# A change to a kernel

A Trainium2 kernel in raw Bass. Each change is traced through the code before it is run; then its result is given, and at the end why.

## The inputs

From the reference program:

~~~python
D_MODEL = 1024
BATCH = 1
SEQ = 128
DEPTH = 1
DEC_BATCH = 1
DEC_SEQ = 512
PAST_LEN = 256
GRID_W = 64
CONV_WIDTH = 512
CONV_K = 3
NA_HEADS = 8
NA_HEAD_DIM = 64
NA_WIDTH = NA_HEADS * NA_HEAD_DIM
WIN_H = 8
WIN_W = 16
COL_BLOCK = 16
COL_BAND = 32
PEER_HEADS = 8
PEER_KEY_DIM = 256
N_KEYS = 128
N_EXPERTS = N_KEYS * N_KEYS
PEER_TOPK = 16
PEER_BLOCK = 128
LN_EPS = 1e-5
NEG_INF = -1e30
ALPHA = (2 * DEPTH) ** 0.25
BETA = (8 * DEPTH) ** -0.25
IN_COLS = 3 * CONV_WIDTH + 3 * NA_WIDTH + 2 * D_MODEL
IN_SPLITS = (CONV_WIDTH, 2 * CONV_WIDTH, 3 * CONV_WIDTH,
             3 * CONV_WIDTH + NA_WIDTH, 3 * CONV_WIDTH + 2 * NA_WIDTH,
             3 * CONV_WIDTH + 3 * NA_WIDTH, 3 * CONV_WIDTH + 3 * NA_WIDTH + D_MODEL)
kernel_name = "hybrid_flow_shortconv_natten_peer_step"
_drawn_inputs = setup_inputs
def setup_inputs(seed: int = 0) -> dict:
    key = jax.random.key(seed)
    ks = jax.random.split(key, 24)
    def nrm(k, shape, s):
        return jax.random.normal(k, shape, jnp.float32) * s
    cache_shape = (DEC_BATCH, DEPTH, PAST_LEN, NA_HEADS, NA_HEAD_DIM)
    return {
        'x_prompt': nrm(ks[0], (BATCH, SEQ, D_MODEL), 1.0),
        'x_sample': nrm(ks[1], (DEC_BATCH, DEC_SEQ, D_MODEL), 1.0),
        'cache_k': nrm(ks[2], cache_shape, 1.0),
        'cache_v': nrm(ks[3], cache_shape, 1.0),
        'c': nrm(ks[4], (DEC_BATCH, D_MODEL), 1.0),
        'c_ctx': nrm(ks[5], (D_MODEL,), 1.0),
        'w_ada': nrm(ks[6], (DEPTH, D_MODEL, 6 * D_MODEL), 0.5 * D_MODEL ** -0.5),
        'b_ada': nrm(ks[7], (DEPTH, 6 * D_MODEL), 0.02),
        'w_in': nrm(ks[8], (DEPTH, D_MODEL, IN_COLS), D_MODEL ** -0.5),
        'conv_w': nrm(ks[9], (DEPTH, CONV_K, CONV_WIDTH), CONV_K ** -0.5),
        'w_conv_out': nrm(ks[10], (DEPTH, CONV_WIDTH, D_MODEL), CONV_WIDTH ** -0.5),
        'w_na_out': nrm(ks[11], (DEPTH, NA_WIDTH, D_MODEL), NA_WIDTH ** -0.5),
        'rpb': nrm(ks[12], (DEPTH, NA_HEADS, 2 * WIN_H - 1, 2 * WIN_W - 1), 0.1),
        'w_o': nrm(ks[13], (DEPTH, D_MODEL, D_MODEL), BETA * D_MODEL ** -0.5),
        'ln1_g': 1.0 + nrm(ks[14], (DEPTH, D_MODEL), 0.02),
        'ln1_b': nrm(ks[15], (DEPTH, D_MODEL), 0.02),
        'w_query': nrm(ks[16], (DEPTH, D_MODEL, PEER_HEADS * PEER_KEY_DIM), D_MODEL ** -0.5),
        'sub_keys': nrm(ks[17], (DEPTH, PEER_HEADS, 2, N_KEYS, PEER_KEY_DIM // 2), (PEER_KEY_DIM // 2) ** -0.5),
        'expert_u': nrm(ks[18], (DEPTH, N_EXPERTS, D_MODEL), D_MODEL ** -0.5),
        'expert_v': nrm(ks[19], (DEPTH, N_EXPERTS, D_MODEL), BETA),
        'ln2_g': 1.0 + nrm(ks[20], (DEPTH, D_MODEL), 0.02),
        'ln2_b': nrm(ks[21], (DEPTH, D_MODEL), 0.02),
    }
def setup_inputs(seed=0):
    import zlib
    import numpy as np
    out = dict(_drawn_inputs(seed))
    spreads = {}
    factors = {'cache_k': 7.762, 'cache_v': 6.773, 'rpb': 64.0, 'ln2_g': 8.702, 'ln2_b': 8.108}
    for name, (base, spread) in spreads.items():
        noise = np.random.default_rng([zlib.crc32(name.encode()), seed]).standard_normal(out[name].shape)
        drawn = base * np.exp(spread * noise) if base else spread * noise
        out[name] = __import__('jax').numpy.asarray(drawn.astype(out[name].dtype))
    for name, factor in factors.items():
        out[name] = (out[name] * factor).astype(out[name].dtype)
    return out
~~~

## The kernel

This version passes the check below. Parts that the changes do not touch are left out, as marked.

~~~python
from contextlib import ExitStack
import numpy as np
import concourse.bass as bass
from concourse import mybir
ALU = mybir.AluOpType
ACT = mybir.ActivationFunctionType
AX = mybir.AxisListType.X
F32 = mybir.dt.float32
U32 = mybir.dt.uint32
P = 128
D = 1024
KD = D // P
CTX, LAT = 128, 512
NT = CTX + LAT
TILES = NT // P
SECTIONS = ((0, CTX), (CTX, LAT))
GRID_W, ROWS = 64, 8
PAST = 256
HEADS, HD = 8, 64
WIN_W, COL_BLOCK, COL_BAND = 16, 16, 32
WIDE = COL_BLOCK + COL_BAND
BLOCKS = GRID_W // COL_BLOCK
RPB_H, RPB_W = 15, 31
PEER_HEADS, TOPK, NKEYS = 8, 16, 128
# ... lines 25 to 28 left out
GROUP = 8
# ... lines 30 to 35 left out
HALF = 512
MERGE = ("gconv", "gna", "branch")
# ... lines 38 to 41 left out
ORDER = (0, 1, 3, 4, 2)
TURN = {e: n for n, e in enumerate(ORDER)}
ENDING = (0, 1, 2, 3, 4)
DENSE = (3, 4)
GATHERED = 3
DTOK = len(DENSE) * P
KEYHALF = NKEYS // 2
STREAM = 2 * NKEYS
RING = 4
BATCH = 8
# ... lines 52 to 80 left out
PROJ = (0, 2, 1, 5, 3, 4)
ADA_AFTER = ((), (4,), (5,), (6,), (7,), ())
LATE_ADA, LAST_ADA = (8, 9), (10, 11)
WHOLE, CONV_IN = (5, 3, 4), (0, 2, 1)
PROJ_AT = tuple(range(6)) + tuple(6 + 4 * n for n in range(4))
PROJ_CTX, PROJ_QKV = 6, PROJ_AT[-1]
PIECE_AFTER = {0: 1, 1: 2, 2: 3, 4: 4, 5: 5, 6: 6, 8: 7, 9: 8, 10: 9, 12: 10, 13: 11}
CONV_AFTER = {2: 0, 6: 1, 10: 2, 14: 3}
# ... lines 89 to 94 stand in the diff
    out = [("ctx", b, 0, 0) for b in range(2)]
    out += [("lat", hp, j, par) for hp in range(HEADS // 2) for j in range(BLOCKS) for par in range(2)]
# ... lines 97 to 105 left out
def backbone(nc, x_prompt, x_sample, xT, ck_T, cache_v, c_T, w_ada, b_ada, w_in, convw_T, w_branch,
# ... lines 107 to 109 left out
    mods_d = nc.dram_tensor("mods_d", (2, 6 * D), F32, kind="Internal").ap()
    x1_d = nc.dram_tensor("x1_d", (NT, D), F32, kind="Internal").ap()
    u2_d = nc.dram_tensor("u2_d", (NT, D), F32, kind="Internal").ap()
    def rows(prompt, sample, e):
        return prompt[0] if e == 0 else sample[0, (e - 1) * P:e * P, :]
    with ExitStack() as ctx:
        def sem(name):
            return ctx.enter_context(nc.semaphore(name))
        arena = ctx.enter_context(nc.sbuf_tensor("arena", [P, 53184], F32))
        psum = ctx.enter_context(nc.psum_tensor("psum", [P, 8 * HALF], F32))
        def bank(b, n=1):
            return psum[:, b * HALF:(b + n) * HALF]
# ... lines 122 to 131 left out
        W, W_FLAT, W_PARTS = [[at(o, *shape) for o in W_AT] for shape in ((KD, HALF), (KD * HALF,), (4, KD * P))]
        UR = [at(12288 + 1024 * i, D) for i in range(GROUP)]
        UT = at(20480, KD, NT)
        Aq, Bk, Cy = at(25600, 4, NT), at(28160, 4, NT), at(30720, 4, NT)
        YNA = [at(33280, 4, CTX), at(33792, 4, LAT)]
        CT = at(33792, 4, CTX)
        VB = at(35840, 2 * BLOCKS, HALF)
        MODS = at(35840, 6 * D)[0:2, :]
        CK = at(39936, 4, PAST)
        CV = at(40960, 2, HALF)
        WB = at(41984, HEADS, ROWS, WIDE)
        SK = at(45056, 2 * PEER_HEADS, NKEYS)
        XC, CG = [[at(4096 * i + o, HALF) for i in range(2)] for o in (3072, 3584)]
        V = [at(17408, 1, HALF), at(33792, TILES - 1, HALF)]
        KTOK = at(17920, HALF)
        S = [[at(12288 + HALF * i, HALF) for i in range(2)], [at(8192 + HALF * i, HALF) for i in range(4)]]
        PT = [[at(13312 + HALF * i, HALF) for i in range(2)], [at(10240 + HALF * i, HALF) for i in range(4)]]
        PRM = [[at(12288 + 1024 * i, D) for i in range(5)],
               [at(35840 + 1024 * i, D) for i in range(5)]]
        XB = [at(17408, D), at(43008, D)]
# ... lines 152 to 154 left out
        H = at(25600, KEYHALF, DTOK)
        RINGS = [at(8192 + 1024 * i, D) for i in range(RING)]
        XR = [at(18432, D)] + [at(40960 + 1024 * (e % 2), D) for e in range(1, TILES)]
        U2 = [at(19456, D)] + [at(29696 + 1024 * (e % 2), D) for e in range(1, TILES)]
# ... lines 159 to 162 left out
        U2B = [at(47104, D), at(44032, D), at(47104, D)]
# ... lines 164 to 167 left out
        HOT_I = [at(8192, BATCH, NKEYS), UT[:, :, 4 * P:5 * P]]
# ... lines 169 to 180 left out
        LEFT = keep(HEADS, ROWS, COL_BAND)
        IDN = keep(P)
        IDXF = keep(2 * PEER_HEADS * TOPK)
        EID, GATE, DOTS = [keep(HK).bitcast(U32)], [keep(HK)], [keep(HK)]
        RIGHT_LOW = at(small[0], HEADS // 2, ROWS, COL_BAND)
# ... lines 186 to 190 left out
        MODT, CONVW, MASK, IOTA = keep(16, 2), keep(4, 3), keep(3, COL_BAND), keep(NKEYS)
# ... lines 192 to 202 left out
        UPPER_UT, UPPER_PARTS, PART = 32, 40, 3072
        PARTS_AT = 41984
# ... lines 205 to 212 left out
        def bias_of(h, j):
            if j == 0:
                own = LEFT[:, h, :, :]
            elif j < BLOCKS - 1:
                off = BAND_START[j] - j * COL_BLOCK + COL_BLOCK
                own = WB[:, h, :, off:off + COL_BAND]
            elif h < HEADS // 2:
                own = RIGHT_LOW[:, h, :, :]
# ... lines 221 to 223 left out
            return own.rearrange("p (a r) c -> p a r c", a=2)
        w_land = [sem(f"w_land{i}") for i in range(WSLOTS + 1)]
        part_land = [[sem(f"{kind}_land{c}") for c in range(4)] for kind in MERGE]
        consts_in, x_in, bias_in, ctx_in = sem("consts_in"), sem("x_in"), sem("bias_in"), sem("ctx_in")
        bada_in, keys_in = sem("bada_in"), sem("keys_in")
        cond_in, ada_out, ada_summed = sem("cond_in"), sem("ada_out"), sem("ada_summed")
        silu_step, ada_done, mod_added, modt_done, modt_ready = (
            sem("silu_step"), sem("ada_done"), sem("mod_added"), sem("modt_done"), sem("modt_ready"))
        u_ready, mods_out = sem("u_ready"), sem("mods_out")
        proj_done, proj_out, conv_step = sem("proj_done"), sem("proj_out"), sem("conv_step")
        kt_done, kt_out, cache_out, band_in = sem("kt_done"), sem("kt_out"), sem("cache_out"), sem("band_in")
        sc_done, s_scaled, win_step, max_done, exp_done = (
            sem("sc_done"), sem("s_scaled"), sem("win_step"), sem("max_done"), sem("exp_done"))
        bias_masked, prob_done = sem("bias_masked"), sem("prob_done")
        recip_done, norm_done, pt_done, pt_out, pv_done, po_out = (
            sem("recip_done"), sem("norm_done"), sem("pt_done"), sem("pt_out"), sem("pv_done"), sem("po_out"))
        gates_done, merge_done, sig_out, merge_step = (
            sem("gates_done"), sem("merge_done"), sem("sig_out"), sem("merge_step"))
        prm_in = [sem("prm_in0"), sem("prm_in1")]
        xb_in = sem("xb_in")
        store_out = [sem("store_out0"), sem("store_out1")]
        wo_done, ln_step, sqrt_done, ut_done, ut_out = (
# ... lines 246 to 252 stand in the diff
        gelu_done, weighed = sem("gelu_done"), sem("weighed")
        fin_step, fsqrt_done = sem("fin_step"), sem("fsqrt_done")
        y_out = sem("y_out")
        ctx_u2_in, late_u2_in = sem("ctx_u2_in"), sem("late_u2_in")
        ring_in, ring_out = [sem(f"ring_in{i}") for i in range(RING)], sem("ring_out")
        dgelu_out, spread_done, spread_out = sem("dgelu_out"), sem("spread_done"), sem("spread_out")
        hot_i, hot_j, dense_done = sem("hot_i"), sem("hot_j"), sem("dense_done")
        gated, placed = sem("gated"), sem("placed")
        product, ranks_set = sem("product"), sem("ranks_set")
        zero_set, rank_done, rank_out = sem("zero_set"), sem("rank_done"), sem("rank_out")
        cols_ready, summed = sem("cols_ready"), sem("summed")
        sum_land = u_land + [sem(f"sum_land{i}") for i in range(1, RING)]
        loads = weight_loads()
        slot_of, before, last, counts, landed = {}, {}, {}, [0] * (WSLOTS + 1), {}
# ... lines 267 to 276 left out
        def freed_by(key):
# ... lines 278 to 286 left out
            if kind == "out":
                return wo_done, 1 if key[1] == 0 else TILES
# ... lines 289 to 305 left out
        def pt_buf(n):
            return PT[0][n] if n < 2 else PT[1][n % 4]
# ... lines 308 to 315 stand in the diff
            for dst, src in zip(PRM2[s], (mods_d[s:s + 1, 5 * D:6 * D], ln2_g[0:1, :], ln2_b[0:1, :])):
                eng.dma_start(dst, src.partition_broadcast(P)).then_inc(prm2_in, 16)
# ... lines 318 to 321 left out
        def landings():
# ... lines 323 to 325 left out
            fetched += [("sum", 1, q, sum_slot(q)) for q in range(ROUND * GATE_ROUNDS)]
            fetched += [("score", 2, k, k % GROUP) for k in range(first, HK)]
            fetched += [("sum", 1, q, sum_slot(q)) for q in range(ROUND * GATE_ROUNDS, HK)]
# ... lines 329 to 338 left out
        def _(sp):
            sp.wait_ge(cond_in, 48)
            for key in loads:
                if key == ("conv", 1, 1):
                    sp.wait_ge(proj_out, PROJ_AT[6 + 1])
                    sp.wait_ge(mods_out, 32)
# ... lines 345 to 353 left out
                dst, done = W_FLAT[slot_of[key]], w_land[slot_of[key]]
                if key[0] in MERGE and key[2] == 1:
                    if key[0] == "gconv":
                        for c in range(4):
                            sp.wait_ge(gates_done, 8 * key[1] + c + 1)
                            part = slice(c * KD * P, (c + 1) * KD * P)
                            for i, block in ((0, 6), (1, 8)):
                                own = W_PARTS[slot_of[MERGE[i], key[1], 1]]
                                sp.dma_start(own[:, c, :], w_in[block + 1, :, part]).then_inc(part_land[i][c], 16)
                            sp.wait_ge(merge_done, 8 * key[1] + c + 1)
                            own = W_PARTS[slot_of["branch", key[1], 1]]
                            sp.dma_start(own[:, c, :], w_branch[1, :, part]).then_inc(part_land[2][c], 16)
                    continue
                if before[key]:
                    sp.wait_ge(*freed_by(before[key]))
                kind = key[0]
                if kind == "ada":
                    sp.dma_start(dst, w_ada[key[1]]).then_inc(done, 16)
                elif kind == "in":
                    sp.dma_start(dst, w_in[key[2]]).then_inc(done, 16)
                elif kind == "conv":
                    part = slice(key[2] * KD * P, (key[2] + 1) * KD * P)
                    for i, block in enumerate(CONV_IN):
                        sp.dma_start(W_PARTS[slot_of[key]][:, i, :], w_in[block, :, part]).then_inc(done, 16)
                elif kind in ("gconv", "gna"):
                    i = MERGE.index(kind)
                    if key[1] == 0:
                        sp.dma_start(dst, w_in[6 + 2 * i]).then_inc(done, 16)
                    else:
                        early = slice(0, 3 * KD * P)
                        sp.dma_start(dst[:, early], w_in[6 + 2 * i, :, early]).then_inc(done, 16)
                        sp.wait_ge(conv_step, 14 + CONV_OPS * (3 + i))
                        sp.dma_start(dst[:, 3 * KD * P:], w_in[6 + 2 * i, :, 3 * KD * P:]).then_inc(part_land[i][3], 16)
                elif kind == "branch":
                    sp.dma_start(dst, w_branch[key[2]]).then_inc(done, 16)
                elif kind == "out":
                    sp.dma_start(dst, w_o[key[2]]).then_inc(done, 16)
                else:
                    sp.dma_start(dst, w_query[key[2]]).then_inc(done, 16)
# ... lines 393 to 401 stand in the diff
                    sp.wait_ge(q_done, 4 * TILES)
                    all_stored(sp)
                if n == 2 * RING:
                    sp.wait_ge(mods_out, 32)
                    load_x1(sp, 0)
                    load_norm(sp, 0)
                if n == STORE_AT:
                    store_y(0)
                if n == NKEYS:
                    sp.wait_ge(placed, BATCHES)
                if n == NKEYS + 1:
                    sp.wait_ge(summed, GATE_ROUNDS)
                if n >= RING:
                    sp.wait_ge(ring_out, n - RING + 1)
# ... lines 416 to 419 left out
                sp.dma_start(RINGS[n % RING], src).then_inc(ring_in[n % RING], 16)
            for e in ENDING[1:]:
                store_y(e)
            sp.wait_ge(y_out, 16 * TILES)
            sp.wait_ge(cache_out, 32)
        @block.gpsimd
        def _(pool):
            pool.dma_start(MODS, b_ada[0:1, :].partition_broadcast(2)).then_inc(bada_in, 16)
            pool.wait_ge(cond_in, 48)
            for k in range(KD):
                pool.dma_start(UT[:, k, :], xT[k * P:(k + 1) * P, :]).then_inc(x_in, 16)
# ... lines 431 to 437 left out
            def mask_bias(out, h0, h1, j):
                off = BAND_START[j] - j * COL_BLOCK + COL_BLOCK
                mask = MASK[:, MASK_OF[j]:MASK_OF[j] + 1, :].unsqueeze(1).to_broadcast([P, h1 - h0, ROWS, COL_BAND])
                pool.tensor_tensor(out, WB[:, h0:h1, :, off:off + COL_BAND], mask, ALU.add).then_inc(bias_masked, 1)
            pool.wait_ge(kt_out, 1)
            pool.dma_start(new_k[0, 0].rearrange("t h d -> t (h d)"), KTOK).then_inc(cache_out, 16)
            pool.wait_ge(mod_added, mod_adds(9) + 1)
            pool.dma_start(mods_d[:, 0:5 * D], MODS[:, 0:5 * D]).then_inc(mods_out, 16)
            pool.wait_ge(mods_out, 16)
            for c in range(4):
                pool.dma_start(CK[:, c, :], ck_T[c * P:(c + 1) * P, :]).then_inc(ctx_in, 16)
            def fetch_row(table, number, slot, land):
                pool.indirect_dma_start(slot, None, table[0], bass.IndirectOffsetOnAxis(ap=number, axis=0)).then_inc(land, 16)
            def fetch(table, numbers, slots, lands, b0):
# ... lines 452 to 491 left out
            def last_values():
                pool.wait_ge(summed, ROUNDS)
                for k in range(BESIDE, HK):
                    pool.wait_ge(v_free, HK + k - 7)
                    pool.wait_ge(ring_out, NKEYS + 1 + PACED_FROM + PACE * (k - BESIDE) // (HK - BESIDE))
                    if k // GROUP % 2 == 0:
# ... lines 498 to 505 stand in the diff
                    fetch_row(expert_v, EID[0][:, k:k + 1], UR[k % GROUP], v_land[k % GROUP])
                pool.wait_ge(v_free, HK + GROUP)
# ... lines 508 to 512 left out
            pool.wait_ge(mod_added, mod_adds(11))
            pool.dma_start(mods_d[:, 5 * D:6 * D], MODS[:, 5 * D:6 * D]).then_inc(mods_out, 16)
# ... lines 515 to 522 left out
            for i, half in enumerate(RIGHT_HIGH):
                h0 = HEADS // 2 + 2 * i
                for h in (h0, h0 + 1):
                    raw = WB[:, h, :, 0:COL_BAND].rearrange("p (a r) c -> p a r c", a=2)
                    mask = MASK[:, 2:3, :].unsqueeze(1).to_broadcast([P, 2, ROWS // 2, COL_BAND])
                    pool.tensor_tensor(bias_of(h, BLOCKS - 1), raw, mask, ALU.add).then_inc(bias_masked, 1)
# ... lines 529 to 532 left out
            pool.wait_ge(store_out[0], 32)
            pool.dma_start(U2B[0], u2_d[0:P, :]).then_inc(ctx_u2_in, 16)
# ... lines 535 to 537 left out
                fetch_row(expert_u, EID[0][:, k:k + 1], UR[k % GROUP], u_land[k % GROUP])
            first_values()
# ... lines 540 to 545 stand in the diff
            for k in range(GROUP * SCORED_GROUPS, GROUP * SCORED_GROUPS + GROUP):
                pool.wait_ge(summed, LAST_SUM[k % GROUP] + 1)
# ... lines 548 to 552 left out
        def _(pe):
            def ada(g):
                w = weights(pe, ("ada", g))
                if g >= LATE_ADA[0] + 2:
                    pe.wait_ge(mod_added, mod_adds(g - 2))
# ... lines 558 to 564 left out
            def ada_sum(g):
                pe.wait_ge(ada_out, g + 1)
                if g >= 2:
                    pe.wait_ge(mod_added, mod_adds(g - 2))
                pe.matmul(sum_bank(g)[0:2, :], SEL, PARTS4[g % 2], start=True, stop=True).then_inc(ada_summed, 1)
            def project(s, n):
# ... lines 571 to 575 left out
                if s == 0:
# ... lines 577 to 579 left out
                    for c in range(1 if values else 4):
                        for k in range(KD):
# ... lines 582 to 585 left out
                            else:
                                own = w[:, k, c, :] if g in CONV_IN else w[:, k, c * P:(c + 1) * P]
# ... lines 588 to 602 left out
            def project_piece(m):
                c, i = divmod(m, len(CONV_IN))
                weights(pe, ("conv", 1, c))
                own = W_PARTS[slot_of["conv", 1, c]][:, i, :].rearrange("p (k n) -> p k n", n=P)
# ... lines 607 to 785 left out
            def value_half(n, d):
                own = H[:, n, d * P:(d + 1) * P] if n < KEYHALF else upper(n - KEYHALF, 1)[:, d, :]
# ... lines 788 to 798 left out
            def section(s):
                t0, n_tok = SECTIONS[s]
                tok = slice(t0, t0 + n_tok)
                for hf in range(2):
                    for c in range(4):
# ... lines 804 to 807 left out
                        for k in range(KD):
                            pe.matmul(bank(0)[:, 0:n_tok], wc[:, k, :], UT[:, k, tok], start=k == 0, stop=k == KD - 1)
                        wn = merge_weights(pe, "gna", s, hf, c)
                        for k in range(KD):
                            mm = pe.matmul(bank(1)[:, 0:n_tok], wn[:, k, :], UT[:, k, tok], start=k == 0,
                                           stop=k == KD - 1)
                        mm.then_inc(gates_done, 1)
                        if d >= 1:
                            pe.wait_ge(merge_step, 2 * d - 1)
# ... lines 817 to 821 left out
                        for k in range(4):
                            mm = pe.matmul(bank(3)[:, 0:n_tok], wb[:, 4 + k, :], YNA[s][:, k, :], start=k == 0,
# ... lines 824 to 842 stand in the diff
                            mm = pe.matmul(bank(2 * (e % 2) + hf), MT[s][:, k, loc], w[:, k, :], start=k == 0,
                                           stop=k == KD - 1)
                    mm.then_inc(wo_done, 1)
                    if e > tiles[0]:
                        turn_u2(e - 1)
                if s == 0:
                    for g in LAST_ADA:
                        ada(g)
                    turn_u2(0)
# ... lines 852 to 858 stand in the diff
                    if i >= 2:
                        if i >= 6:
# ... lines 861 to 867 left out
                for i in range(4 * tiles[0], 4 * tiles[-1] + 4):
                    e, qg = ORDER[i // 4], i % 4
                    w = weights(pe, ("query", s, qg))
                    pe.wait_ge(ut_out, e + 1)
                    if i >= 2:
                        pe.wait_ge(q_out, i - 1)
                    for c in range(4):
                        for k in range(KD):
                            mm = pe.matmul(bank(i % 2)[:, c * P:(c + 1) * P], w[:, k, c * P:(c + 1) * P],
                                           UT[:, k, e * P:(e + 1) * P], start=k == 0, stop=k == KD - 1)
                    mm.then_inc(q_done, 1)
                    if i == 4:
                        turn_u2(tiles[-1])
                    if i > 4 * tiles[0]:
                        key_scores(i - 1)
                key_scores(4 * tiles[-1] + 3)
# ... lines 884 to 907 left out
        def _(act):
# ... lines 909 to 919 left out
            for i in range(PROJ_CTX):
# ... lines 921 to 926 left out
                if PROJ[i] == 5:
                    dst, src = V[0][:, 0, :], bank(i % 2)
                else:
                    dst = {0: Aq, 2: Bk, 1: Cy, 3: Aq, 4: Bk}[PROJ[i]][:, :, 0:CTX]
                    src = bank(i % 2).rearrange("p (c t) -> p c t", t=P)
                act.activation(dst, src, ACT.Copy).then_inc(proj_out, 1)
            def take_projection():
                for i in range(PROJ_CTX, PROJ_QKV):
# ... lines 935 to 937 left out
                    if WHOLE[n] == 5:
                        dst = V[1][:, c, :]
                    else:
                        dst = {3: Aq, 4: Bk}[WHOLE[n]][:, c, CTX:NT]
                    if WHOLE[n] == 3:
                        dst = dst.rearrange("p (j r c) -> p r j c", j=BLOCKS, r=ROWS)
# ... lines 944 to 947 left out
            def take_piece(m):
# ... lines 949 to 952 left out
                dst = (XC[c % 2], CG[c % 2], Cy[:, c, CTX:NT])[i]
# ... lines 954 to 956 left out
            def scale(n):
# ... lines 958 to 960 left out
                if UNITS[n][0] == "ctx":
                    dst, src = s_buf(n), bank(n)
                else:
                    dst, src = s_buf(n)[:, PAST:HALF], unit_bank(6, n)
# ... lines 965 to 977 left out
            def take_out(n):
# ... lines 979 to 983 left out
                if kind == "ctx":
                    own = slice(HD * a, HD * a + HD)
                    act.activation(YNA[0][own], src[own].rearrange("p (a b) -> p a b", a=4),
                                   ACT.Copy).then_inc(po_out, 1)
                else:
                    dst = YNA[1][:, a, :].rearrange("p (r c) -> p r c", c=GRID_W)[:, :, j * COL_BLOCK:(j + 1) * COL_BLOCK]
# ... lines 990 to 1023 left out
            def normalise(n):
                act.wait_ge(recip_done, n + 1)
                act.activation(s_buf(n), s_buf(n), ACT.Copy, scale=RINV[:, n % 3, 0:1]).then_inc(prob_done, 1)
# ... lines 1027 to 1029 left out
            def load_x(e):
                act.dma_start(XB[min(e, 1)], rows(x_prompt, x_sample, e)).then_inc(xb_in, 16)
            def section(s):
# ... lines 1033 to 1037 left out
                own = mods_d[s:s + 1, :]
                for n, row in ((0, own[:, 2 * D:3 * D]), (1, ln1_g[0:1, :]), (2, ln1_b[0:1, :]),
                               (3, own[:, 4 * D:5 * D]), (4, own[:, 3 * D:4 * D])):
                    act.dma_start(PRM[s][n], row.partition_broadcast(P)).then_inc(prm_in[s], 16)
                for i in range(8):
                    d = 8 * s + i
                    act.wait_ge(gates_done, d + 1)
                    if d >= 1:
                        act.wait_ge(merge_step, 2 * d)
                    src = bank(0, 2).rearrange("p (a b) -> p a b", a=2)[:, :, 0:n_tok]
                    act.activation(SG[s], src, ACT.Sigmoid).then_inc(sig_out, 1)
                    if s == 1 and i == WEIGH_STEP:
                        weigh(0)
                if s == 0:
                    act.wait_ge(cache_out, 32)
# ... lines 1053 to 1059 stand in the diff
                    if s == 0:
# ... lines 1061 to 1078 stand in the diff
                    if i >= 2:
                        act.wait_ge(ss_done, i - 1)
                    act.activation(QT[s][i % 2], bank(i % 2).rearrange("p (c t) -> p c t", t=P), ACT.Copy
# ... lines 1082 to 1085 left out
                keep_scores(4 * tiles[-1] + 3)
# ... lines 1087 to 1089 left out
            def expert_gelu(m):
                act.wait_ge(ring_out, 2 * m + 2)
                if m in FREED_BY_RANK:
                    act.wait_ge(topk_step, 80 * (TURN[FREED_BY_RANK[m]] + 1))
# ... lines 1094 to 1100 stand in the diff
                if m == (KEYHALF + UPPER_PARTS) // 2:
                    act.wait_ge(pick_step, PICKED[2])
                if m < KEYHALF // 2:
                    dst, src = H[:, 2 * m:2 * m + 2, :], bank(m % 4).rearrange("p (a b) -> p a b", a=2)
                else:
                    dst, src = upper(2 * m - KEYHALF, 2), bank(m % 4).rearrange("p (a b) -> p a b", a=4)
                act.activation(dst, src, ACT.Gelu).then_inc(dgelu_out, 1)
            def gate_hot(i):
                d, t0 = divmod(i * BATCH, P)
                act.wait_ge(hot_i, i + 1)
                for t in range(BATCH):
                    own = HOT_I[i % 2][:, t, :]
                    act.activation(own, own, ACT.Copy, scale=SPREAD[DENSE[d]][:, 2, t0 + t:t0 + t + 1]
                                   ).then_inc(gated, 1)
            def take_numbers():
                act.wait_ge(rank_done, 1)
                act.activation(by_round(BY_PICK[0]), by_quad(bank(5)[:, 0:P]), ACT.Copy).then_inc(rank_out, 1)
            def take_weights():
                act.wait_ge(rank_done, 2)
                act.activation(by_round(BY_PICK[1]), by_quad(bank(4)[:, 0:P]), ACT.Copy).then_inc(rank_out, 1)
# ... lines 1121 to 1124 left out
            def take_spread(e):
                d = DENSE.index(e)
                act.wait_ge(spread_done, d + 1)
                act.activation(SPREAD[e], bank(5 - d)[:, 0:3 * P].rearrange("p (a b) -> p a b", a=3), ACT.Copy
# ... lines 1129 to 1159 left out
        def _(dve):
# ... lines 1161 to 1178 left out
            def add_mods(g):
                dve.wait_ge(ada_summed, g + 1)
                own = MODS[:, g * HALF:(g + 1) * HALF]
# ... lines 1182 to 1196 left out
            def convolve():
                own = slice(0, CTX)
# ... lines 1199 to 1215 left out
            def convolve_piece(c):
                base, h, ct, bg = 14 + CONV_OPS * c, XC[c % 2], CG[c % 2], Cy[:, c, CTX:NT]
# ... lines 1218 to 1262 left out
            def score(e, lo, hi):
                for k in range(lo, hi):
                    b = k % GROUP
                    dve.wait_ge(u_land[b], LANDED["score", e, k])
                    dve.tensor_tensor_reduce(UR[b], UR[b], U2B[e], 1.0, 0.0, ALU.mult, ALU.add,
                                             DOTS[e % 2][:, k:k + 1]).then_inc(u_free, 1)
            def context_attention():
# ... lines 1270 to 1275 left out
                dve.wait_ge(mod_added, mod_adds(9))
                dve.tensor_scalar(MODS[:, 4 * D:5 * D], MODS[:, 4 * D:5 * D], 1.0, None, ALU.add).then_inc(mod_added, 1)
# ... lines 1278 to 1290 left out
            def route(e, part):
                base = PICKED[e] - PICKS_OF[e]
                val = VAL.rearrange("p (h s k) -> p h s k", s=2, k=TOPK)
                numbered = NUMBERED.rearrange("p (h s k) -> p h s k", s=2, k=TOPK)
                cube = [P, PEER_HEADS, TOPK, TOPK]
                if part == 0:
# ... lines 1297 to 1307 stand in the diff
                if part or e:
                    dve.wait_ge(pick_step, base + ROUTE_AT[part])
                step = [base + ROUTE_AT[part]]
# ... lines 1311 to 1319 left out
                digits = DIGITS[e] if e in DENSE else (AF, BF)
                gate = DGATE[e] if e in DENSE else GATE[e % 2]
# ... lines 1322 to 1372 left out
                else:
                    if e == 1:
                        done(dve.scalar_tensor_tensor(PICKS, AF, float(NKEYS), BF, ALU.mult, ALU.add))
                        settle()
                        done(dve.tensor_copy(EID[1], PICKS))
                    elif e not in DENSE:
                        done(dve.scalar_tensor_tensor(EID[e % 2], AF, float(NKEYS), BF, ALU.mult, ALU.add))
                    dve.wait_ge(gexp_done, TURN[e] + 1)
                    done(dve.tensor_reduce(GSUM, smax, AX, ALU.add))
# ... lines 1382 to 1384 left out
                    done(dve.tensor_tensor(gate.rearrange("p (h k) -> p h k", k=TOPK), smax,
                                           GSUM.unsqueeze(2).to_broadcast([P, PEER_HEADS, TOPK]), ALU.mult))
                assert step[0] == base + (ROUTE_AT[part + 1] if part < PARTS - 1 else PICKS_OF[e]), (part, step[0] - base)
            def section(s):
                n_tok = SECTIONS[s][1]
                tiles = (0,) if s == 0 else (1, 2, 3, 4)
                for i in range(8):
# ... lines 1392 to 1395 left out
                    dve.tensor_tensor(sg, sg, bank(2, 2).rearrange("p (a b) -> p a b", a=2)[:, :, 0:n_tok],
                                      ALU.mult).then_inc(merge_step, 1)
                    dve.wait_ge(merge_step, 2 * d + 1)
# ... lines 1399 to 1422 stand in the diff
                    for g in LAST_ADA:
                        add_mods(g)
            def rank_keys(e, qg):
                si = 4 * TURN[e] + qg
# ... lines 1427 to 1450 left out
            def begin_finish(e):
                prm, base, x1 = PRM2[min(e, 1)], FIN * e, X1B[e]
                y = {0: YS, 1: YS, 2: YS_LATE, 3: bank(2, 2), 4: bank(4, 2)}[e]
                if e in DENSE:
                    dve.wait_ge(dense_done, DENSE.index(e) + 1)
# ... lines 1456 to 1516 left out
            def hot(i):
# ... lines 1518 to 1525 left out
                for dst, keys, done in ((HOT_I, keys_i, hot_i), (HOT_J, keys_j, hot_j)):
                    dve.tensor_tensor(dst[i % 2], keys.to_broadcast(full), IOTA.unsqueeze(1).to_broadcast(full),
                                      ALU.is_equal).then_inc(done, 1)
            def gate_products(i):
# ... lines 1530 to 1533 left out
                own = H[:, :, cols]
                dve.tensor_tensor(own, src[:, 0:KEYHALF, :], own, ALU.mult)
                own = at(0, UPPER_UT, DTOK)[:, :, cols]
                dve.tensor_tensor(own, src[:, KEYHALF:KEYHALF + UPPER_UT, :], own, ALU.mult)
                own = UT[:, d:KD:2, 0:2 * P].rearrange("p q (c t) -> p c q t", c=2)[:, :, :, t0:t0 + BATCH]
                gate = src[:, KEYHALF + UPPER_UT:KEYHALF + UPPER_PARTS, :].rearrange("p (c q) t -> p c q t", c=2)
                dve.tensor_tensor(own, gate, own, ALU.mult)
                own = at(PARTS_AT, 3, PART)[:, :, 0:8 * DTOK].rearrange("p a (q t) -> p a q t", q=8)[:, :, :, cols]
                gate = src[:, KEYHALF + UPPER_PARTS:NKEYS, :].rearrange("p (a q) t -> p a q t", a=3)
                dve.tensor_tensor(own, gate, own, ALU.mult).then_inc(product, 1)
# ... lines 1544 to 1553 left out
            dve.wait_ge(ctx_u2_in, 16)
            context_rows(FIRST_ROWS)
# ... lines 1556 to 1562 stand in the diff
                    + [(rank_keys, 4, qg) for qg in range(4)] + [(route, 4, part) for part in range(PARTS)]
                    + [(rank_keys, 2, qg) for qg in range(4)] + [(route, 2, part) for part in range(PARTS)]):
# ... lines 1565 to 1573 left out
            dve.wait_ge(q_done, 4 * TILES)
# ... lines 1575 to 1587 left out
LNS = 11
FIN = 9
# ... lines 1590 to 1592 left out
PICKS_OF = [ROUTE_AT[-1] + {1: 1, 3: -1, 4: -1}.get(e, 0) for e in range(TILES)]
PICKED = {e: sum(PICKS_OF[a] for a in ORDER[:n + 1]) for n, e in enumerate(ORDER)}
# ... lines 1595 to 1607 left out
PACE = NKEYS - RING - 2 - PACED_FROM
assert (HK - BESIDE) % (2 * GROUP) == 0 and BESIDE % (2 * GROUP) == 0 and GATE_ROUNDS % 4 == 0
# ... lines 1610 to 1619 stand in the diff
def bias_at():
    p, h, i, w = np.ogrid[0:P, 0:HEADS, 0:ROWS, 0:WIDE]
    r, q = p // COL_BLOCK, p % COL_BLOCK
    return 15 - q + h * RPB_H * RPB_W + (ROWS - 1 - r + i) * RPB_W + w
def kernel(**inputs):
# ... lines 1625 to 1631 left out
    def tiles(w, parted=()):
# ... lines 1633 to 1636 left out
    laid = {
# ... lines 1638 to 1640 left out
        "w_ada": tiles(i["w_ada"][0]), "b_ada": i["b_ada"], "w_in": tiles(i["w_in"][0], (0, 1, 2, 6, 7, 8, 9)),
        "convw_T": i["conv_w"][0].reshape(3, 4, P).transpose(2, 1, 0),
        "w_branch": tiles(_np.concatenate([i["w_conv_out"][0], i["w_na_out"][0]], axis=0), (0, 1)),
        "bias_rows": rpb[bias_at()],
        "w_o": tiles(i["w_o"][0]), "ln1_g": i["ln1_g"], "ln1_b": i["ln1_b"], "w_query": tiles(i["w_query"][0]),
        "sub_keys_T": i["sub_keys"][0].reshape(2 * PEER_HEADS, NKEYS, P).transpose(2, 0, 1),
        "expert_u": i["expert_u"], "expert_v": i["expert_v"], "ln2_g": i["ln2_g"], "ln2_b": i["ln2_b"],
        "expert_uT": i["expert_u"][0].reshape(NKEYS, NKEYS, KD, P).transpose(0, 3, 2, 1).reshape(NKEYS, P, D),
# ... lines 1649 to 1663 left out
~~~

## The check

Each version is built for the chip and then run in the instruction-level simulator with its race detector on. The run must end, and the outputs must be finite and agree with the reference within bounds. A version can fail by a data race, a semaphore race, a deadlock, NaN or inf, wrong values, a read of memory that it has not written, or a refusal by the build. The simulator fills memory that was never written with NaN and refuses most reads of bytes that still belong to an earlier tile. The race detector takes semaphore waits and drains, with what follows from them, as order. Queue order serves between TensorE's matmuls and transposes, except in the row-tile case below; on another engine it does not order a compute instruction's write after an earlier compute instruction's read, whatever the distance. It also counts as data races, when nothing orders them, two engines on one PSUM bank and 32-partition quadrant, reads included; two matmuls from different row tiles of one tiling mode into one bank and quadrant; and two Pool instructions in which different Q7 cores both read or both write the same 16 partitions, the cores being counted from each operand's start partition. A wait on an engine's compute instruction covers its earlier compute instructions. Most reads of SBUF or PSUM bytes last written under another tensor's name are refused, padding included.

## Change 1, to the kernel above

~~~diff
--- before.py
+++ after.py
@@ -89,6 +89,8 @@
 CONV_OPS = 5
 ADA_AT = {0: (), 1: (8, 9), 2: (), 3: (), 4: ()}
 SUMS_AT = {0: (), 1: (), 2: (8, 9), 3: (), 4: ()}
+def ln_base(e):
+    return LNS * e if e < 2 else LNS + (LNS - 2) * (e - 1)
 def mod_adds(g):
     return g + 1 if g < 4 else g + 2 if g < 10 else g + 3
 def units():
@@ -246,7 +248,8 @@
             sem("wo_done"), sem("ln_step"), sem("sqrt_done"), sem("ut_done"), sem("ut_out"))
         q_done, q_out, ss_done, ss_out, topk_step, pick_step, gexp_done = (
             sem("q_done"), sem("q_out"), sem("ss_done"), sem("ss_out"), sem("topk_step"), sem("pick_step"), sem("gexp_done"))
-        x1_in, u2_in = [sem(f"x1_in{e}") for e in range(TILES)], sem("u2_in")
+        x1_in = [sem(f"x1_in{e}") for e in range(TILES)]
+        u2_part, u2_made, u2_stored = sem("u2_part"), sem("u2_made"), sem("u2_stored")
         prm2_in, u_land, v_land = sem("prm2_in"), [sem(f"u_land{i}") for i in range(GROUP)], [
             sem(f"v_land{i}") for i in range(GROUP)]
         u_free, v_free = sem("u_free"), sem("v_free")
@@ -308,8 +311,8 @@
         def unit_bank(b, n):
             return bank(b + n % 2)[:, 0:PAST]
         def all_stored(eng):
-            eng.wait_ge(store_out[0], 80)
-            eng.wait_ge(store_out[1], 48)
+            eng.wait_ge(store_out[0], 64)
+            eng.wait_ge(store_out[1], 32)
         def load_x1(eng, e):
             eng.dma_start(X1B[e], x1_d[e * P:(e + 1) * P, :]).then_inc(x1_in[e], 16)
         def load_norm(eng, s):
@@ -393,9 +396,6 @@
             def store_y(e):
                 sp.wait_ge(fin_step, FIN * (e + 1))
                 sp.dma_start(rows(y_prompt, y_sample, e), X1B[e]).then_inc(y_out, 16)
-            sp.wait_ge(store_out[1], 32)
-            sp.wait_ge(merge_step, 32)
-            sp.dma_start(U2B[1], u2_d[P:2 * P, :]).then_inc(u2_in, 16)
             sp.wait_ge(q_done, 4 * TILES - 3)
             for n in range(STREAM):
                 if n == RING:
@@ -498,8 +498,21 @@
                         fetch_row(expert_v, EID[0][:, k:k + 1], UR[k % GROUP], u_land[k % GROUP])
                     else:
                         fetch_row(expert_v, EID[0][:, k:k + 1], VR[2][k % GROUP], v_land[k % GROUP])
+            def second_input(e):
+                pool.wait_ge(ln_step, ln_base(e + 1))
+                pool.wait_ge(prm_in[1], 80)
+                dst = U2B[1] if e == 1 else U2[e]
+                pool.tensor_tensor(dst, XR[e], PRM[1][3], ALU.mult).then_inc(u2_part, 1)
+                pool.wait_ge(u2_part, e)
+                pool.tensor_tensor(dst, dst, PRM[1][4], ALU.add).then_inc(u2_made, 1)
             def first_values():
                 for k in range(HK):
+                    for e in (1, 2):
+                        if k == VALUES_IN_MERGE + NORM_ROWS * (e - 1) + GROUP:
+                            second_input(e)
+                    if k == VALUES_IN_MERGE + 2 * NORM_ROWS + GROUP:
+                        pool.wait_ge(u2_made, 2)
+                        pool.dma_start(u2_d[2 * P:3 * P, :], U2[2]).then_inc(u2_stored, 16)
                     if k < GROUP:
                         pool.wait_ge(u_free, HK + k + 1)
                     pool.wait_ge(v_free, k + 1)
@@ -540,6 +553,7 @@
             routed(1)
             score_rows(1, 0, HK)
             routed(2)
+            pool.wait_ge(u2_stored, 16)
             pool.dma_start(U2B[2], u2_d[2 * P:3 * P, :]).then_inc(late_u2_in, 16)
             score_rows(2, 0, GROUP * SCORED_GROUPS)
             gate_rounds()
@@ -824,19 +838,25 @@
                                            stop=k == 3)
                         mm.then_inc(merge_done, 1)
                 pe.wait_ge(merge_step, 16 * (s + 1))
+                if s == 0:
+                    pe.wait_ge(mod_added, mod_adds(9) + 1)
+                    for m in range(16):
+                        mm = pe.transpose(bank(5)[:, 2 * m:2 * m + 2], MODS[:, 3 * D + m * P:3 * D + (m + 1) * P], IDN[0:2, 0:2])
+                    mm.then_inc(modt_done, 1)
                 tiles = (0,) if s == 0 else (1, 2, 3, 4)
                 def turn_u2(e):
-                    pe.wait_ge(ln_step, LNS * (e + 1))
+                    pe.wait_ge(ln_step, ln_base(e + 1))
                     if e >= 1:
                         pe.wait_ge(ut_out, e)
+                    own = XR[e] if e else U2[e]
                     for k in range(KD):
                         mm = pe.transpose(bank(4, 2)[:, k * P:(k + 1) * P],
-                                          U2[e][:, k * P:(k + 1) * P], IDN)
+                                          own[:, k * P:(k + 1) * P], IDN)
                     mm.then_inc(ut_done, 1)
                 for e in tiles:
                     loc = slice((e - tiles[0]) * P, (e - tiles[0] + 1) * P)
                     if e >= 3:
-                        pe.wait_ge(ln_step, LNS * (e - 2) + 1)
+                        pe.wait_ge(ln_step, ln_base(e - 2) + 1)
                     for hf in range(2):
                         w = weights(pe, ("out", s, hf))
                         for k in range(KD):
@@ -852,7 +872,7 @@
                     for g in LAST_ADA:
                         ada_sum(g)
                 else:
-                    pe.wait_ge(ln_step, LNS * tiles[-1] + 1)
+                    pe.wait_ge(ln_step, ln_base(tiles[-1]) + 1)
                 pe.wait_ge(keys_in, 16)
                 def key_scores(i):
                     pe.wait_ge(q_out, i + 1)
@@ -1053,7 +1073,7 @@
                 load_x(s)
                 tiles = (0,) if s == 0 else (1, 2, 3, 4)
                 for e in tiles:
-                    act.wait_ge(ln_step, LNS * e + 6)
+                    act.wait_ge(ln_step, ln_base(e) + 6)
                     act.activation(RSTD[:, 0:1], MV[:, 1:2], ACT.Sqrt).then_inc(sqrt_done, 1)
                     if e + 1 in tiles:
                         load_x(e + 1)
@@ -1061,18 +1081,27 @@
                         for g in LAST_ADA:
                             take_partial(g)
                     act.wait_ge(ut_done, e + 1)
-                    act.activation(UT[:, :, e * P:(e + 1) * P], bank(4, 2).rearrange("p (k t) -> p k t", t=P),
-                                   ACT.Copy).then_inc(ut_out, 1)
-                    act.wait_ge(ln_step, LNS * (e + 1))
+                    if e:
+                        act.wait_ge(modt_ready, 2)
+                        for k in range(KD):
+                            mm = act.activation(UT[:, k, e * P:(e + 1) * P], bank(4, 2)[:, k * P:(k + 1) * P], ACT.Identity,
+                                                scale=MODT[:, KD + k, s:s + 1], bias=MODT[:, k, s:s + 1])
+                        mm.then_inc(ut_out, 1)
+                    else:
+                        act.activation(UT[:, :, e * P:(e + 1) * P], bank(4, 2).rearrange("p (k t) -> p k t", t=P),
+                                       ACT.Copy).then_inc(ut_out, 1)
+                    act.wait_ge(ln_step, ln_base(e + 1))
                     act.dma_start(x1_d[e * P:(e + 1) * P, :], XR[e]).then_inc(store_out[e % 2], 16)
-                    if e not in DENSE:
+                    if e == 0:
                         act.dma_start(u2_d[e * P:(e + 1) * P, :], U2[e]).then_inc(store_out[e % 2], 16)
                 def keep_scores(i):
                     if i >= 4:
                         e = ORDER[i // 4]
                         act.wait_ge(ss_done, i + 1)
+                        if i == 4 * TURN[4]:
+                            act.wait_ge(u2_made, 2)
                         if i == 4 * TURN[2]:
-                            act.wait_ge(store_out[0], 80)
+                            act.wait_ge(store_out[0], 64)
                         act.activation(LATE[e][:, i % 4, :], bank(2 + i % 2), ACT.Copy).then_inc(ss_out, 1)
                 for i in range(4 * tiles[0], 4 * tiles[-1] + 4):
                     act.wait_ge(q_done, i + 1)
@@ -1094,7 +1123,7 @@
                 if m == FREED_BY_ROUTE:
                     act.wait_ge(pick_step, PICKED[1])
                 if m == FREED_BY_STORE:
-                    act.wait_ge(store_out[1], 48)
+                    act.wait_ge(store_out[1], 32)
                 if m == KEYHALF // 2:
                     act.wait_ge(y_out, 16)
                     act.wait_ge(q_done, 4 * TILES)
@@ -1297,11 +1326,12 @@
                     dve.wait_ge(ranks_set, 1)
                     dve.wait_ge(topk_step, 80 * (TURN[e] + 1))
                 if part == 0 and e == 1:
-                    dve.wait_ge(store_out[1], 48)
+                    dve.wait_ge(store_out[1], 32)
+                    dve.wait_ge(ut_done, 4)
                 if part == PARTS - 1 and e == 2:
                     dve.wait_ge(rank_done, 1)
                 if part == 3 and e == 1:
-                    dve.wait_ge(store_out[0], 64)
+                    dve.wait_ge(u2_stored, 16)
                     dve.wait_ge(ut_done, TILES)
                 if part == 3 and e == 3:
                     dve.wait_ge(ss_done, 4 * TILES)
@@ -1399,24 +1429,30 @@
                     dve.tensor_tensor(MT[s][:, i, :], sg[:, 0, :], sg[:, 1, :], ALU.add).then_inc(merge_step, 1)
                     if s == 1:
                         context_rows(MERGE_ROWS[i])
+                if s == 0:
+                    dve.wait_ge(modt_done, 2)
+                    dve.tensor_copy(MODT, bank(5)[:, 0:32].rearrange("p (a b) -> p a b", b=2)).then_inc(modt_ready, 1)
                 for e in tiles:
-                    base = LNS * e
-                    xr, xb, u2 = XR[e], XB[s], U2[e]
+                    base = ln_base(e)
+                    xr, xb = XR[e], XB[s]
                     dve.wait_ge(wo_done, e + 1)
                     dve.wait_ge(prm_in[s], 80)
                     dve.wait_ge(xb_in, 16 * (e + 1))
                     if e >= 3:
-                        dve.wait_ge(store_out[e % 2], 32 * (e // 2))
+                        dve.wait_ge(store_out[e % 2], 16 if e == 3 else 48)
+                        dve.wait_ge(u2_made, e - 2)
                     dve.tensor_tensor(xr, bank(2 * (e % 2), 2), PRM[s][0], ALU.mult).then_inc(ln_step, 1)
                     dve.wait_ge(ln_step, base + 1)
                     dve.scalar_tensor_tensor(xr, xb, ALPHA, xr, ALU.mult, ALU.add).then_inc(ln_step, 1)
                     dve.wait_ge(ln_step, base + 2)
                     statistics(ln_step, base + 2, xr)
                     normed(ln_step, base + 2, xr, PRM[s][1], PRM[s][2], sqrt_done, e + 1)
-                    dve.wait_ge(ln_step, base + 9)
-                    dve.tensor_tensor(u2, xr, PRM[s][3], ALU.mult).then_inc(ln_step, 1)
-                    dve.wait_ge(ln_step, base + 10)
-                    dve.tensor_tensor(u2, u2, PRM[s][4], ALU.add).then_inc(ln_step, 1)
+                    if e == 0:
+                        u2 = U2[0]
+                        dve.wait_ge(ln_step, base + 9)
+                        dve.tensor_tensor(u2, xr, PRM[s][3], ALU.mult).then_inc(ln_step, 1)
+                        dve.wait_ge(ln_step, base + 10)
+                        dve.tensor_tensor(u2, u2, PRM[s][4], ALU.add).then_inc(ln_step, 1)
                     if s == 1:
                         context_rows(NORM_ROWS)
                 if s == 0:
@@ -1556,7 +1592,7 @@
             latent_attention()
             section(1)
             choose(1)
-            dve.wait_ge(u2_in, 16)
+            dve.wait_ge(u2_made, 1)
             k = 0
             for n, (do, e, part) in enumerate(
                     [(rank_keys, 3, qg) for qg in range(4)] + [(route, 3, part) for part in range(PARTS)]
@@ -1610,10 +1646,11 @@
 FIRST_ROWS = 30
 PAIR_ROWS = (6, 6, 4, 2, 6, 6, 4, 2, 6, 6, 4, 2, 6, 6, 2, 2)
 BEFORE_MERGE = 17
-MERGE_ROWS, NORM_ROWS = (11, 13, 13, 13, 14, 14, 12, 2), 4
+MERGE_ROWS, NORM_ROWS = (11, 13, 13, 13, 14, 14, 12, 2), 5
 WEIGH_STEP = 0
-CHOICE_ROWS = (4, 3, 3, 3, 3, 3, 3, 3, 3, 3)
+CHOICE_ROWS = (3, 3, 3, 3, 3, 3, 3, 2, 2, 2)
 assert sum(MERGE_ROWS[:WEIGH_STEP + 1]) + BEFORE_MERGE + FIRST_ROWS + sum(PAIR_ROWS) == HK and len(CHOICE_ROWS) == 4 + PARTS
+VALUES_IN_MERGE = sum(MERGE_ROWS[WEIGH_STEP + 1:])
 assert sum(MERGE_ROWS[WEIGH_STEP + 1:]) + 4 * NORM_ROWS + sum(CHOICE_ROWS) == HK
 _OUTS = [((1, CTX, D), "y_prompt"), ((1, LAT, D), "y_sample"), ((1, 1, CTX, HEADS, HD), "new_k"),
          ((1, 1, CTX, HEADS, HD), "new_v")]
~~~

### Trace

1. Hunks in order.
 - `ln_base(e)`: new base values for `ln_step`.
 - Semaphores: `u2_in` is gone; `u2_part`, `u2_made` and `u2_stored` are new.
 - `all_stored`: `store_out` thresholds 80/48 become 64/32.
 - SP: the load of `U2B[1]` from `u2_d` and its waits on `store_out[1]` and `merge_step` are removed.
 - Pool: `second_input(e)` for tiles 1 and 2 (`XR`, `PRM[1]`, `U2B[1]`, `U2[2]`), called inside `first_values`; a store of `U2[2]` to `u2_d`; a wait on `u2_stored` before the `U2B[2]` load.
 - PE: in section 0, 16 transposes of `MODS[:, 3*D:5*D]` into bank 5 with a `modt_done` increment; `turn_u2` now reads `XR[e]` for e ≥ 1; waits rebased.
 - ACT: evacuation of `UT` with per-partition scale and bias from `MODT`; only tile 0's `u2_d` store remains; waits rebased; `keep_scores` waits on `u2_made`.
 - ACT `expert_gelu` and DVE `route`: thresholds changed.
 - DVE: `tensor_copy(MODT, bank(5)...)`; the u2 ops only for e == 0; waits on `u2_made`.
 - Row constants `NORM_ROWS`, `CHOICE_ROWS`, `VALUES_IN_MERGE`.

2. `ln_base`, with LNS = 11. Values for e = 0..5: 0, 11, 20, 29, 38, 47. Tile 0 issues 2 + 7 + 2 = 11 increments and the later tiles 9 each, since the base + 9 and base + 10 steps are under `if e == 0`. ACT's `ln_base(e) + 6` stays within the same statistics chain. PE's `ln_base(tiles[-1]) + 1` = 39 is the first op of tile 4, which is the read of its output banks. The counts agree.

3. `store_out` counts. Index 0: tile 0 stores x1 and u2 (32), tile 2 x1 (48), tile 4 x1 (64). Index 1: tile 1 (16), tile 3 (32). `all_stored` at 64/32, DVE's wait of 16 for e == 3 and 48 for e == 4, ACT's 32 and 64 all match the totals at those points.

4. Does DVE's rewrite of the `XR` slot at tile 3 run into readers of tile 1? `XR` alternates on `e % 2`, so tile 3 reuses tile 1's slot. Readers are the x1 store (`store_out[1]` ≥ 16), Pool's product (`u2_made` ≥ 1) and PE's `turn_u2(1)`. On PE, `turn_u2(1)` follows tile 2's matmuls and precedes tile 3's, whose `wo_done` DVE awaits at 4; a wait on an engine's compute instruction covers its earlier compute instructions. All three readers are ordered. Tile 4 is the same, with `u2_made` ≥ 2 and `wo_done` 5.

5. Can Pool and DVE wait on each other around `second_input`? `VALUES_IN_MERGE` = 13+13+13+14+14+12+2 = 81. Pool stops at k = 89 for `ln_step` ≥ 20, having issued rows 0..88. DVE uses rows 0..80 in the merge, then finishes tile 1 (`ln_step` 20) before taking rows 81..85. Pool then reaches k = 94 and waits for 29, with rows up to 93 issued; tile 2 reaches 29 before rows 86..90. Tile 3 needs `u2_made` 1, given at k = 89; tile 4 needs 2, given at k = 94. The store is at k = 99. No cycle shows in the printed lines. The row sums: NORM adds 4, CHOICE falls from 31 to 27, so the assert holds.

6. Pool's two ops: the add reads `dst`, written by the multiply, and `u2_part` ≥ e (1, then 2) stands between them. That wait matters, as the Trainium skill's GPSIMD page says consecutive Pool instructions are no barrier between cores. Operands are SBUF. `PRM[1]` is covered by `prm_in[1]` ≥ 80.

7. Semantics of the ACT evacuation. MODS columns 3D..4D are the shift and 4D..5D the scale with 1.0 added in `context_attention`. `MODT[:, KD + k]` holds the scale for block k and `MODT[:, k]` the shift, column s the section. `ACTIVATE` gives func(scale * in + bias), so `UT` equals x·(1+scale)+shift transposed. `MODT` is 16 × 2, matching bank 5's 32 columns. The formula is right provided the bytes transposed are still the modulation rows.

8. Are those bytes still there? PE waits `merge_step` ≥ 16, then `mod_added` ≥ `mod_adds(9) + 1` = 12, then reads `MODS[:, 3*D + m*P : ...]` for m = 0..15. `MODS = at(35840, 6 * D)[0:2, :]` spans arena floats 35840..41983 on partitions 0 and 1. The transposes read 35840 + 3072 = 38912 up to 40959. For m = 8 the first float is 39936; for m = 15 the last is 40959.

9. Who else touches 39936..40959? `CK = at(39936, 4, PAST)` has 4 × 256 = 1024 floats, so 39936..40959: exactly columns 4D..5D of MODS. Its writer is on Pool:
`pool.wait_ge(mod_added, mod_adds(9) + 1)`, then `pool.dma_start(mods_d[:, 0:5 * D], MODS[:, 0:5 * D])`, then `pool.wait_ge(mods_out, 16)`, then four `pool.dma_start(CK[:, c, :], ck_T[...])`. The printed run is contiguous. In the earlier version MODS 0:5D was copied to DRAM, and after that its 4D..5D columns were given up to CK.

10. Does anything order the CK load with the transposes? Pool's load waits on `mod_added` 12 and its own store only; neither follows from `modt_done` reaching 2. PE's transposes wait on `merge_step` 16 and `mod_added` 12; neither implies `ctx_in`. Both become ready from the same `mod_added` 12, and PE additionally needs all sixteen `merge_step` increments of section 0. Partitions 0 and 1 belong to both, as c = 0..3 writes all 128 partitions of CK. For c = 0 the load covers floats 39936..40191, read by the transposes m = 8 and 9; for c = 3, 40704..40959, read by m = 14 and 15. So a DMA write and TensorE reads of the same SBUF bytes stand unordered. If a left-out wait on `ctx_in` ordered the load first, the scale would be cache keys and the output wrong; no possible line orders the transposes before the load, since the Pool lines are printed.

11. Remaining places. Bank 5 between the MODT copy and `turn_u2(0)`: PE waits `ln_step` 11, and DVE's copy precedes those increments. Whether `ada` uses bank 5 is in left-out lines. The second write of `MODT` against earlier readers rests on left-out lines too. `route` part 0 for e == 1 adds `ut_done` 4 for `XR` reads and part 3 waits `u2_stored`; nothing wrong shows.

12. Weighing: the counts, the Pool fetch pacing and the `XR` reuse close. The transposes of `MODS[:, 4*D:5*D]` against the `CK` load do not, on any schedule. The forecast is a reported data race; wrong scale values for the sample rows would be the consequence if the load lands first.

Verdict before the run: it fails with a data race (chance of passing: 5 in 100).

### Result

The version failed with a data race.

~~~text
RaceCondition: Single-core race (core 0)
READ(arena) without proper synchronization with prior op WRITE(arena) that updates ctx_in to 16, but this READ only waited on ctx_in >= 0. The prior op is SDMA packets on SWDGE queue 0 (qPoolDynamic) engines 0,1,2,3,4,5,6,7,8,9,10,11,12,13,14,15 (#17 on engine 0).
Prior Instruction I-778 :  PL DMACopy wait:S[mods_out]>=16 out=[dt.float32@arena_set+39936:[[53184, 128], [1, 256]]] in=[dt.float32@in_ck_T_dram_set:[[256, 128], [1, 256]]] queue=qPoolDynamic mode=Copy oob_is_err=True cce_op=AluOpType.bypass single_packet=False ant_dge_precooked=False  update:S[ctx_in]+=16
Current Instruction I-4388 :  PE Matmult out=[dt.float32@psum_set+2576:[[4096, 128], [1, 2]]] in=[dt.float32@arena_set+50176:[[53184, 2], [1, 2]], dt.float32@arena_set+39936:[[53184, 2], [1, 128]]] start_tensor_calc=True stop_tensor_calc=True is_transpose=True tile_size=(32, 128) tile_position=(0, 0) 
~~~

## Trying a fix

Step 10 found it: I-778 is the `CK` load for c = 0, awaiting `mods_out` 16; I-4388 is transpose m = 8, at float 39936. The load must await `modt_done` 2. PE shows `ctx_in` 0, so no earlier `CK` use there; moving the transposes needs unprinted lines.

~~~diff
--- before.py
+++ after.py
@@ -445,4 +445,5 @@
             pool.dma_start(mods_d[:, 0:5 * D], MODS[:, 0:5 * D]).then_inc(mods_out, 16)
             pool.wait_ge(mods_out, 16)
+            pool.wait_ge(modt_done, 2)
             for c in range(4):
                 pool.dma_start(CK[:, c, :], ck_T[c * P:(c + 1) * P, :]).then_inc(ctx_in, 16)
~~~

All four `CK` loads now start after the last transpose, which covers the earlier fifteen. Pool's next printed wait, `mod_adds(11)`, already lies behind `modt_done` 2 on DVE, so a deadlock needs a left-out Pool instruction that section 0's merge awaits. Remaining risks are hidden: the left-out `VB` writer over columns 3D..4D, bank 5 against the late `ada` matmuls, and the new Pool reads. On balance a pass is more likely than not. Chance of passing: 72 in 100.

The patched version passed the check.

The run confirms that the added wait orders the `CK` load after all sixteen transposes, and no hidden fault showed; the patched version was not run on a chip. The patch cures the fault: the load, and what Pool issues behind it, now starts only after section 0's merge and the transposes. The forecast's doubts on `VB` and bank 5 guessed at left-out lines.

## Why change 1 failed

Before the change, the copy to `mods_d` protected these columns: both sections' scale and shift for u2 came from there through `PRM`, so `MODS[:, 4*D:5*D]` could be given up once `mods_out` reached 16. The transposes are a new reader of the on-chip bytes.

The deciding rule, from the message, is that nothing orders the read with the DMA write. The Trainium skill's architecture page calls unsynchronised access to the same memory a real hazard, so a chip can be harmed: likely cache keys used as scale (not run).

The trace in hindsight. The forecast was right. Steps 8 to 10 decided it.

One claim in step 10 is too strong: "no possible line orders the transposes before the load, since the Pool lines are printed". Pool lines ahead of `mask_bias` are left out, so this rested partly on unseen lines. The result settles it, and also the doubt about a left-out `ctx_in` wait, since the read had not waited for any `ctx_in` increment. Step 10's "only" also passes over the printed `pool.wait_ge(kt_out, 1)` ahead of the load; by the message it did not order the two.

Step 6 gives a reason for the `u2_part` wait that does not fit. Both Pool operations work on whole tiles from partition 0, so each Q7 core reads only what it wrote itself, and the skill's rule about different cores does not bear on them.

Step 11's doubts on bank 5 and `MODT` also rested on left-out lines; the patched version, which differs only in the Pool wait, passed the check. The other counts hold.

To carry over. When a change adds a later read of an on-chip buffer that had already been copied out to DRAM, find what is next written over those bytes and check that this write is ordered after the new reader, not only after the copy.
